# A change to a kernel

A Trainium2 kernel in Tile. Each change is traced through the code before it is run; then its result is given, and at the end why.

## The inputs

From the reference program:

~~~python
D_MODEL = 1024
BATCH = 1
SEQ = 512
DEPTH = 1
DEC_BATCH = 1
DEC_SEQ = 64
PAST_LEN = 512
CHUNK = 64
N_HEADS = 16
KV_HEADS = 4
HEAD_DIM = 64
GROUP = N_HEADS // KV_HEADS
WINDOW = 128
N_WIN_CHUNKS = WINDOW // CHUNK
BAND = WINDOW + CHUNK
CONV_W = 31
D_CONV = D_MODEL
D_FF = ((8 * D_MODEL // 3 + 255) // 256) * 256
NUM_BUCKETS = 32
MAX_DISTANCE = 128
EPS = 1e-6
NEG = -1e30
Q_W = N_HEADS * HEAD_DIM
KV_W = KV_HEADS * HEAD_DIM
IN_W = Q_W + 2 * KV_W + 2 * D_CONV + 2 * D_MODEL
kernel_name = "chunk_causal_hybrid_swa_conformer_step"
_drawn_inputs = setup_inputs
def setup_inputs(seed: int = 0) -> dict:
    key = jax.random.key(seed)
    ks = jax.random.split(key, 32)
    f32 = jnp.float32
    nrm = lambda k, s, sc: jax.random.normal(k, s, f32) * sc
    return {
        "x_prompt": nrm(ks[0], (BATCH, SEQ, D_MODEL), 1.0),
        "x_sample": nrm(ks[1], (DEC_BATCH, DEC_SEQ, D_MODEL), 1.0),
        "cache_k": nrm(ks[2], (DEPTH, DEC_BATCH, WINDOW, KV_HEADS, HEAD_DIM), 1.0),
        "cache_v": nrm(ks[3], (DEPTH, DEC_BATCH, WINDOW, KV_HEADS, HEAD_DIM), 1.0),
        "cache_conv": nrm(ks[4], (DEPTH, DEC_BATCH, CONV_W - 1, D_CONV), 0.5),
        "c_prompt": nrm(ks[5], (BATCH, D_MODEL), 1.0),
        "c_sample": nrm(ks[6], (DEC_BATCH, D_MODEL), 1.0),
        "rel_table": nrm(ks[7], (NUM_BUCKETS, N_HEADS), 0.5),
        "w_ada": nrm(ks[8], (DEPTH, D_MODEL, 6 * D_MODEL), 0.5 * D_MODEL ** -0.5),
        "b_ada": nrm(ks[9], (DEPTH, 6 * D_MODEL), 0.01),
        "norm1_g": 1.0 + nrm(ks[10], (DEPTH, D_MODEL), 0.02),
        "norm2_g": 1.0 + nrm(ks[11], (DEPTH, D_MODEL), 0.02),
        "w_in": nrm(ks[12], (DEPTH, D_MODEL, IN_W), D_MODEL ** -0.5),
        "sink": nrm(ks[13], (DEPTH, N_HEADS), 0.5),
        "w_attn_out": nrm(ks[14], (DEPTH, Q_W, D_MODEL), Q_W ** -0.5),
        "dw_w": nrm(ks[15], (DEPTH, CONV_W, D_CONV), CONV_W ** -0.5),
        "dw_b": nrm(ks[16], (DEPTH, D_CONV), 0.01),
        "conv_ln_g": 1.0 + nrm(ks[17], (DEPTH, D_CONV), 0.02),
        "conv_ln_b": nrm(ks[18], (DEPTH, D_CONV), 0.01),
        "w_conv_out": nrm(ks[19], (DEPTH, D_CONV, D_MODEL), D_CONV ** -0.5),
        "w_out": nrm(ks[20], (DEPTH, D_MODEL, D_MODEL), D_MODEL ** -0.5),
        "w_ffn_up": nrm(ks[21], (DEPTH, D_MODEL, 2 * D_FF), D_MODEL ** -0.5),
        "w_ffn_down": nrm(ks[22], (DEPTH, D_FF, D_MODEL), D_FF ** -0.5),
        "final_g": 1.0 + nrm(ks[23], (D_MODEL,), 0.02),
    }
def setup_inputs(seed=0):
    import zlib
    import numpy as np
    out = dict(_drawn_inputs(seed))
    spreads = {}
    factors = {'rel_table': 5.102,
     'b_ada': 3.868,
     'norm1_g': 2.773,
     'norm2_g': 8.0,
     'sink': 64.0,
     'dw_b': 8.0,
     'conv_ln_g': 23.231,
     'conv_ln_b': 46.683,
     'final_g': 8.078}
    for name, (base, spread) in spreads.items():
        noise = np.random.default_rng([zlib.crc32(name.encode()), seed]).standard_normal(out[name].shape)
        drawn = base * np.exp(spread * noise) if base else spread * noise
        out[name] = __import__('jax').numpy.asarray(drawn.astype(out[name].dtype))
    for name, factor in factors.items():
        out[name] = (out[name] * factor).astype(out[name].dtype)
    return out
~~~

## The kernel

This version passes the check below. Parts that the changes do not touch are left out, as marked.

~~~python
import math
from contextlib import ExitStack
import numpy as np
import concourse.bass as bass
import concourse.tile as tile
from concourse import mybir
from concourse._compat import with_exitstack
from concourse.masks import make_identity
F32 = mybir.dt.float32
BF16 = mybir.dt.bfloat16
F32R = mybir.dt.float32r
AF = mybir.ActivationFunctionType
ALU = mybir.AluOpType
PSUM = bass.MemoryType.PSUM
DRAM = bass.MemoryType.DRAM
P = 128
D = 1024
KT = D // P
NS = 64
NP = 512
NT = NS + NP
CA = 320
CB = NT - CA
HALF = ((0, CA), (CA, NT))
SEG = (((0, NS, 1), (NS, CA, 0)), ((CA, NT, 0),))
HB = NT // 2
HALF2 = ((0, HB), (HB, NT))
SEG2 = (((0, NS, 1), (NS, HB, 0)), ((HB, NT, 0),))
NCH = NT // 64
DFF = 2816
FT = DFF // P
CW = 31
HIST = CW - 1
ZW = HIST + NS + HIST + NP
YW = NT + HIST
EPS = 1e-6
WINDOW = 128
BAND = WINDOW + 64
NB_KEYS = WINDOW + NT
NBLK = NB_KEYS // 64
V_N1, V_N2, V_NF, V_LG, V_LB, V_DB, V_BA, V_DW, V_SK, V_CT = 0, 8, 16, 24, 32, 40, 48, 96, 344, 352
V_W = 368
SH1, SC1, GT1, SH2, SC2, GT2 = 0, 8, 16, 24, 32, 40
N_EARLY = 4
SIDE = 5
LOADS = (0, -1, 1, 2, 3, -2, 4, 5, 6, 7)
ROW_SH = (0, 6)
ROW_AT = 4
COL_SH = tuple(k for k in range(KT) if k not in ROW_SH)
ENG = mybir.EngineType
TAPS = (2, 1, 1)
EARLY, LESS = 8, 2
FCH = ((0, 8), (8, 16), (16, 22))
N_PRE = 8
S_ORDER = (1, 6, 2, 5, 7, 3, 4)
LO_V = ((6, 7), (6, 5, 7, 3))
H2_FROM = 3
ROWS, ROWS_AT = 6, 3
N_GLU = [("g", i) if s == 0 else ("a", i) for i in range(8) for s in range(2)]
N_P0 = [("v", 0), ("k", 0)] + [("q", i) for i in range(4)]
N_P1 = [("v", 1), ("k", 1)] + [("q", 4 + i) for i in range(4)]
N_GA = [("ga", i) for i in range(8)]
N_GB = [("gb", i) for i in range(8)]
N_IN = N_GLU + N_P0 + N_P1 + N_GB[:N_EARLY] + N_GA + N_GB[N_EARLY:]
@with_exitstack
def layer_kernel(ctx: ExitStack, tc: tile.TileContext, a):
    nc = tc.nc
    cp = ctx.enter_context(tc.tile_pool(name="cp", bufs=1))
    ps = ctx.enter_context(tc.tile_pool(name="ps", bufs=1, space=PSUM))
    dr = ctx.enter_context(tc.tile_pool(name="dr", bufs=1, space=DRAM))
    def sb(shape, tag, dt=F32, bufs=1):
        return cp.tile(shape, dt, tag=tag, name=tag, bufs=bufs)
    def bank(tag):
        return ps.tile([P, 512], F32, tag=tag, name=tag)
    def bank2(tag):
        return ps.tile([P, 2, 512], F32, tag=tag, name=tag)
    vec = sb([P, V_W], "vec")
    nc.sync.dma_start(out=vec, in_=a["vec"])
    one = sb([P, P], "one")
    nc.vector.memset(one, 1.0)
    crow = []
    for g in range(2):
        t = sb([P, D], f"kv{2 + g}")
        (nc.vector if g else nc.gpsimd).memset(t, 0.0)
        nc.sync.dma_start(out=t[0:1], in_=a["crow"][:, D * g : D * g + D])
        crow.append(t)
    ident = sb([P, P], "ident")
    make_identity(nc, ident)
    ones = sb([P, P], "ones")
    nc.vector.memset(ones, 1.0 / D)
    one1 = sb([1, P], "one1")
    nc.vector.memset(one1, 1.0)
# ... lines 93 to 97 left out
    nc.vector.memset(epsc, EPS)
    def rstd_rows(out, sqs, n, mk, whole=True):
        c = {CA: 80, CB: 128, HB: 96}[n]
        m = n // c
        st = out[:c, 504 : 504 + m]
        rs = sb([P, 4], "rs", bufs=2)[:c, :m]
        dgs = []
        def zero():
            nc.tensor.matmul(st, lhsT=one1[:, :c], rhs=zc[0:1].to_broadcast([1, m]), start=True, stop=False)
        def add(sq, last):
            for j in range(m):
                nc.tensor.matmul(
                    st[:, j : j + 1], lhsT=sq[:, j * c : j * c + c], rhs=ones[:, 0:1], start=False, stop=last and j == m - 1
                )
        def root():
            nc.scalar.activation(out=rs, in_=st, func=AF.Sqrt, bias=epsc[:c])
            nc.vector.reciprocal(out=rs, in_=rs)
            dg = mk()[:c, :n].rearrange("p (j x) -> p j x", x=c)
            dgs.append(dg)
            for j in range(m):
                if j % 2:
                    nc.scalar.activation(out=dg[:, j], in_=ident[:c, :c], func=AF.Copy, scale=rs[:, j : j + 1])
                else:
                    nc.vector.tensor_scalar(out=dg[:, j], in0=ident[:c, :c], scalar1=rs[:, j : j + 1], scalar2=None, op0=ALU.mult)
        def spread():
            for j in range(m):
                nc.tensor.matmul(out[:, j * c : j * c + c], lhsT=one[:c], rhs=dgs[0][:, j], start=True, stop=True)
            return out[:, :n]
        zero()
        if not whole:
            return add, root, spread
        for i, sq in enumerate(sqs):
            add(sq, i == len(sqs) - 1)
        root()
        return spread()
    def to_psum(cbs, g, tag):
        t = bank2(tag).rearrange("p a b -> p (a b)")
        nc.scalar.copy(out=t, in_=cbs[g])
        cbs[g] = t
    def shift_split(x, o, hi, lo, f, h):
        for s0, s1, g in SEG[h]:
            xs = x[:, s0 - o : s1 - o]
            nc.scalar.activation(out=hi[:, s0:s1], in_=xs, func=AF.Identity, bias=ada[:, f, g : g + 1])
            nc.vector.scalar_tensor_tensor(
                out=lo[:, s0:s1], in0=xs, scalar=ada[:, f, g : g + 1], in1=hi[:, s0:s1].bitcast(F32),
                op0=ALU.add, op1=ALU.subtract,
            )
    def vcol(o, i):
        return vec[:, o + i : o + i + 1]
    ada = sb([P, 48, 2], "ada")
    sc_a = sb([P, 2, KT, 2], "sc_a")
    chunks = []
    for j in range(len(N_IN)):
        chunks.append((("in", j), a["w_in"][j], KT))
    chunks += [(("ao", n), a["w_ao"][n], KT) for n in range(8)]
    chunks += [(("co", n), a["w_co"][n], KT) for n in range(8)]
    chunks += [(("wo", n), a["w_o"][n], KT) for n in range(8)]
    units = []
    for i, (key, _, nk) in enumerate(chunks):
        for k0 in range(0, nk, 4):
            units.append((i, key, k0, min(4, nk - k0), None))
    def add_chunk(key, src, nk, split=True):
        chunks.append((key, src, nk))
        if split:
            for k0 in range(0, nk, 4):
                units.append((len(chunks) - 1, key, k0, min(4, nk - k0), None))
    oldest = {}
    def add_pair(i):
        for x, kind in enumerate("gu"):
            add_chunk(("f" + kind, i), a["w_up"][2 * i + x], KT, False)
        c = len(chunks) - 1
        for m in S_ORDER:
            if i < N_PRE and m < 3:
                continue
            oldest[len(units)] = c if m == 4 else c - 1
            units.append((c, ("st", i, m), 0, 4, (c, m)))
    pre0 = len(chunks)
    for i in range(N_PRE):
        add_chunk(("pre", i), a["w_up"][2 * i], KT, False)
    first_two = [x for i in range(N_PRE + 1) for x in ((i, 1), (i - 1, 2)) if 0 <= x[0] < N_PRE]
    for i, m in first_two:
        oldest[len(units)] = pre0 + max(0, i - (m == 1))
        units.append((pre0 + i, ("st", i, m), 0, 4, (pre0 + i + 1, m)))
    for c, (f0, f1) in enumerate(FCH):
        for i in range(f0, f1):
            add_pair(i)
        for h in range(2 if c == len(FCH) - 1 else 1):
            for n in range(8):
                add_chunk(("fd", n, c, h), a["w_dn"][n][:, f0:f1], f1 - f0)
    units[: 2 * SIDE] = units[0 : 2 * SIDE : 2] + units[1 : 2 * SIDE : 2]
    last_unit = {u[1]: j for j, u in enumerate(units)}
    raws, split = {}, {}
    state = {"raw": 0, "unit": 0}
    RAW, SPL = 4, 4
    hold = {}
    def load_raw():
        i = state["raw"]
        key, src, nk = chunks[i]
        t = sb([P, KT, P], "wraw", bufs=RAW)
        nc.sync.dma_start(out=t[:, :nk], in_=src)
        raws[i] = t
        state["raw"] = i + 1
    sums = {}
    def pair_source(c, m):
        if m in (1, 2):
            return raws[c - 1][:, 4 * m - 4 : 4 * m]
        if m == 4:
            return raws[c][:, 4:8]
        g0, g1, u0, u1 = (raws[c - 1 + x // 2][:, 4 * (x % 2) : 4 * (x % 2) + 4] for x in range(4))
        def total(op, x, y):
            t = pair_sum()
            op(out=t, in0=x, in1=y)
            return t
        if m == 6:
            sums[c, 5] = total(nc.vector.tensor_add, u0, u1)
            sums[c, 6] = total(nc.vector.tensor_sub, sums[c, 5], g0)
        elif m == 7:
            sums[c, 7] = total(nc.vector.tensor_sub, g0, u0)
        elif m == 3:
            sums[c, 3] = total(nc.vector.tensor_sub, g1, sums[c, 6])
        return sums[c, m]
    n_sum = [0]
    def pair_sum():
        n_sum[0] += 1
        return ft([P, 4, P], f"wx{n_sum[0] % 4}")
    def split_unit():
        i, key, k0, n, pair = units[state["unit"]]
        while state["raw"] <= i:
            load_raw()
        src = pair_source(*pair) if pair else raws[i][:, k0 : k0 + n]
        where = hold.get((key, k0))
        if where is None:
            hi = sb([P, 4, P], "whi", F32R, bufs=SPL)[:, :n]
            lo = sb([P, 4, P], "wlo", F32R, bufs=SPL)[:, :n]
        else:
            hi, lo = where()
        nc.scalar.copy(out=hi, in_=src)
        last = key[0] == "fd" and key[2] == len(FCH) - 1
        eng = nc.vector if last or (pair and pair[1] in LO_V[key[1] >= FCH[0][1]]) else nc.gpsimd
        eng.tensor_sub(out=lo, in0=src, in1=hi.bitcast(F32))
        split[key, k0] = (hi, lo)
        state["unit"] += 1
    def weights(key, ahead=2):
        while state["unit"] <= min(len(units) - 1, last_unit[key] + ahead):
            split_unit()
        most = units[last_unit[key]][0] + 1 + RAW
        if state["unit"] < len(units):
            most = min(most, oldest.get(state["unit"], units[state["unit"]][0]) + RAW)
        while state["raw"] < min(len(chunks), most):
            load_raw()
        def w(k, whole=False):
            hi, lo = split[key, k // 4 * 4]
            return hi.rearrange("p k n -> p (k n)") if whole else (hi[:, k % 4], lo[:, k % 4])
        return w
    def mm3(out, w, k, xh, xl, first, last, again=False):
        hi, lo = w(k)
        nc.tensor.matmul(out, lhsT=hi, rhs=xh, start=first, stop=False, skip_group_check=again)
        nc.tensor.matmul(out, lhsT=hi, rhs=xl, start=False, stop=False, skip_group_check=again)
        nc.tensor.matmul(out, lhsT=lo, rhs=xh, start=False, stop=last, skip_group_check=again)
    mmtags = {"l": ["m0", "m1"], "i": 0}
    def mmbank():
        l = mmtags["l"]
        mmtags["i"] += 1
        return bank(l[mmtags["i"] % len(l)])
    def gemm(key, xs, halves=(0, 1)):
        out = []
        for h in halves:
            w = weights(key, 1 + h)
            b = mmbank()
            n = HALF[h][1] - HALF[h][0]
            for k in range(KT):
                xh, xl = xs(k, h)
                mm3(b[:, :n], w, k, xh, xl, k == 0, k == KT - 1)
            out.append(b[:, :n])
        return out
    with tc.tile_pool(name="sp", bufs=1) as sp:
        def st(shape, tag, dt=F32, bufs=1):
            return sp.tile(shape, dt, tag=tag, name=tag, bufs=bufs)
        wat = {}
        def load_wat(k):
            if k % 4 < 2:
                q = sb([P, 2, D], f"qa{2 + k % 4}")
                t = [q[:, 0], q[:, 1].rearrange("p (i n) -> p i n", n=P)]
            else:
# ... lines 282 to 289 left out
        def load_first(k0):
            for i in range(SIDE):
                nc.sync.dma_start(out=raws[i][:, k0 : k0 + 4], in_=a["w_in"][i][:, k0 : k0 + 4])
        def in_pair(tags):
            return tuple(sb([P, 4, P], t, F32R) for t in tags)
        def in_kv(j):
            t = sb([P, 2, 4, P], f"kv{j}", F32R)
            return t[:, 0], t[:, 1]
        for i in range(SIDE):
            raws[i] = sb([P, KT, P], "wraw", bufs=RAW) if i < 3 else st([P, KT, P], f"wraw{i}")
            if i < 4:
                hold[chunks[i][0], 4] = lambda i=i: in_kv(4 + i)
            else:
                hold[chunks[i][0], 0] = lambda: in_pair(("z4", "z5"))
                hold[chunks[i][0], 4] = lambda: in_pair(("z6", "z7"))
        state["raw"] = SIDE
        xt = []
        for q in range(2):
            t = sb([P, 4, NT], f"qa{q}")
            for j in range(4):
                nc.sync.dma_start(out=t[:, j], in_=a["xT"][:, 4 * q + j])
# ... lines 311 to 316 left out
        FULL = ((0, NS, 1), (NS, NT, 0))
        cdram = dr.tile([2, D], F32, tag="cdram", name="cdram")
# ... lines 319 to 328 left out
        def ada_cols(out, wt, cbt, dumps, gs=(0, 1)):
            for g in gs:
                nc.vector.scalar_tensor_tensor(
                    out=dumps[g], in0=wt, scalar=1.0, in1=cbt[g], op0=ALU.mult, op1=ALU.mult,
                    accum_out=out[:, g : g + 1],
                )
        def scales(which, src, bias, norm, k0, k1):
            for k in range(k0, k1):
                nc.vector.scalar_tensor_tensor(
                    out=sc_a[:, which, k], in0=src[:, k], scalar=bias[:, k : k + 1],
                    in1=vcol(norm, k).to_broadcast([P, 2]), op0=ALU.add, op1=ALU.mult,
                )
        def ada_col(k):
            if k in ROW_SH:
                return
            for i in range(KT):
                nc.tensor.matmul(
                    cols[:, 2 * k : 2 * k + 2], lhsT=wat[k][1][:, i], rhs=ct[:, i], start=i == 0, stop=i == KT - 1
                )
        def make_t(k):
            for s0, s1, g in FULL:
                nc.vector.scalar_tensor_tensor(
                    out=xt[k][:, s0:s1], in0=xt[k][:, s0:s1], scalar=sc_a[:, 0, k, g : g + 1],
                    in1=rstd[:, s0:s1], op0=ALU.mult, op1=ALU.mult,
                )
        def shift(k):
            f = SH1 + k
            src = cols[:, 2 * k : 2 * k + 2]
            if k in ROW_SH:
                src = ada[:, f]
                if k == 0:
                    ada_cols(src, wat[k][1], cbs, dumps)
            if k == 0:
                nc.vector.tensor_scalar_add(out=ada[:, f], in0=src, scalar1=vcol(V_BA, f))
            else:
                nc.scalar.activation(out=ada[:, f], in_=src, func=AF.Identity, bias=vcol(V_BA, f))
        def scale(k):
            if k == 0:
                nc.vector.tensor_scalar(
                    out=sc_a[:, 0, k], in0=sc1[:, k], scalar1=vcol(V_N1, k), scalar2=bsn[:, k : k + 1],
                    op0=ALU.mult, op1=ALU.add,
                )
                return
            nc.scalar.activation(
                out=sc_a[:, 0, k], in_=sc1[:, k], func=AF.Identity, scale=vcol(V_N1, k), bias=bsn[:, k : k + 1]
            )
        def row(k, g):
            if k < KT:
                ada_cols(sc1[:, k], wat[k][0], cbs, dumps, (g,))
# ... lines 378 to 394 left out
        def kpass(k, i):
            first, last = k == 0 and i == 0, k == KT - 1 and i == 2
            for h, (c0, c1) in enumerate(HALF):
                for t in range(SIDE):
                    if accs[t][h] is None:
                        continue
                    w = split[chunks[t][0], k // 4 * 4][1 if i == 1 else 0][:, k % 4]
                    x = hl[k] if i == 2 else hh[k]
                    nc.tensor.matmul(
                        accs[t][h], lhsT=w, rhs=x[:, c0:c1], start=first and h == 0, stop=last and (h == 0 or t % 2 == 1)
                    )
        with tc.manual_schedule(engines={ENG.PE, ENG.DVE, ENG.Activation, ENG.Pool}):
# ... lines 407 to 411 left out
            def broadcast(g):
                t = bank2("cva" if g else "sa")
                for j in range(2):
                    nc.tensor.matmul(
                        t[:, j], lhsT=one, rhs=crow[g][:, 512 * j : 512 * j + 512], start=True, stop=True
                    )
                nc.scalar.activation(out=cb[:, g], in_=t.rearrange("p a b -> p (a b)"), func=AF.Silu)
# ... lines 419 to 439 left out
            def keep_up(n):
                for _ in range(n):
                    nc.tensor.matmul(idle, lhsT=zr.to_broadcast([P, P]), rhs=zr.to_broadcast([P, 512]), start=True, stop=True)
            keep_up(6)
            parts_ = [rstd_rows(outs[h], None, c1 - c0, lambda h=h: sb([P, CA], f"gbr{1 - h}" if h else "lsum"), False) for h, (c0, c1) in enumerate(HALF)]
# ... lines 445 to 481 left out
    def hx(k, h):
        c0, c1 = HALF[h]
        return hh[k][:, c0:c1], hl[k][:, c0:c1]
# ... lines 485 to 492 left out
    ap_ = mid.enter_context(tc.tile_pool(name="ap", bufs=1))
    def at(shape, tag, dt=F32, bufs=1):
        return ap_.tile(shape, dt, tag=tag, name=tag, bufs=bufs)
    Z_P = 2 * HIST + NS
    sgs = {}
    def evac_g(h, b):
        c0, c1 = HALF[h]
        if h == 0:
            sgs[0] = at([P, NT], "sv")
        nc.scalar.activation(out=sgs[0][:, c0:c1], in_=b, func=AF.Sigmoid)
    def evac_a(i, h, b):
        z, s = zt[i], sgs[0]
        if h == 0:
            nc.vector.tensor_mul(out=z[:, HIST : HIST + NS], in0=b[:, :NS], in1=s[:, :NS])
            nc.vector.tensor_mul(out=z[:, Z_P : Z_P + CA - NS], in0=b[:, NS:CA], in1=s[:, NS:CA])
            nc.gpsimd.tensor_copy(out=ncv[:, i, 1], in_=z[:, NS : NS + HIST])
        else:
            nc.vector.tensor_mul(out=z[:, Z_P + CA - NS : ZW], in0=b, in1=s[:, CA:NT])
            nc.gpsimd.tensor_copy(out=ncv[:, i, 0], in_=z[:, ZW - HIST : ZW])
            if i:
                pending.append(i)
    pending, active = [], []
    cvtags = {"l": ["cva", "sa"]}
    def run_bg(n, first=None):
        for x in range(n):
            while pending and len(active) < len(cvtags["l"]):
# ... lines 519 to 534 left out
    def conv_done(i, acc):
        nc.scalar.copy(out=zt[i][:, 0:NS], in_=acc[:, 0:NS])
        nc.scalar.copy(out=zt[i][:, NS:NT], in_=acc[:, NS + HIST : YW])
        done.append(i)
        if len(done) == 2:
            ln["sum"] = sb([P, NT], "lsum")
            nc.gpsimd.tensor_add(out=ln["sum"], in0=zt[done[0]][:, :NT], in1=zt[i][:, :NT])
        elif len(done) > 2:
            nc.gpsimd.tensor_add(out=ln["sum"], in0=ln["sum"], in1=zt[i][:, :NT])
    ln = {}
    def conv_tap(i, j, tag):
        if j == 0:
            cvt[i] = bank2(tag)
        acc = cvt[i].rearrange("p a b -> p (a b)")[:, :YW]
        src = zt[i][:, j : j + YW]
        w = vcol(V_DW, i * CW + j)
        if j == 0:
            nc.vector.tensor_scalar(out=acc, in0=src, scalar1=w, scalar2=vcol(V_DB, i), op0=ALU.mult, op1=ALU.add)
        else:
            nc.vector.scalar_tensor_tensor(out=acc, in0=src, scalar=w, in1=acc, op0=ALU.mult, op1=ALU.add)
        if j == CW - 1:
            conv_done(i, acc)
    pbg = []
    def run_pbg(n):
        for _ in range(min(n, len(pbg))):
            pbg.pop(0)()
    def pool_tap(i, j):
        src = zt[i][:, j : j + YW]
# ... lines 563 to 580 left out
    rbd = dr.tile([16, 64 * 255], F32, tag="rbd", name="rbd")
# ... lines 582 to 594 left out
    def proj(kind, i, halves=(0, 1)):
        for h in halves:
            products(kind, i, h)()
# ... lines 598 to 626 left out
    def gbs(i):
        return 4 + (i // 2 + 2) % 4
# ... lines 629 to 644 left out
    def load_bias(p):
        out = []
        for u in range(2):
            t = at([P, 2, BAND], f"bias{u}", bufs=2)
            for i in range(2):
                for s in range(2):
                    hd = (2 * p + s) * 4 + 2 * u + i
                    src = rbd[hd, 63 : 63 + 254 * 64].rearrange("(q r) -> q r", r=254)[:, :BAND]
                    nc.sync.dma_start(out=t[64 * i : 64 * i + 64, s], in_=src)
            out.append(t)
        return out
# ... lines 656 to 668 left out
    def put_k(p, src, c0):
        n = src.shape[-1]
        for s in range(2):
            r = slice(64 * s, 64 * s + 64)
            dst = kh[p][r, s, c0 : c0 + n]
            nc.scalar.copy(out=dst, in_=src[r])
            nc.vector.tensor_sub(out=kl[p][r, s, c0 : c0 + n], in0=src[r], in1=dst.bitcast(F32))
    def put_v(p, src, b0, n, compact=False):
        for s in range(2):
            r = slice(64 * s, 64 * s + 64)
            x = src[r] if compact else src[r, :, 64 * s : 64 * s + 64]
            dst = vh[p][r, b0 : b0 + n, 64 * s : 64 * s + 64]
            nc.scalar.copy(out=dst, in_=x)
            nc.vector.tensor_sub(out=vl[p][r, b0 : b0 + n, 64 * s : 64 * s + 64], in0=x, in1=dst.bitcast(F32))
    def evac_kv_out(t, p, h, b):
        if h == 0:
            nc.scalar.copy(out=t[:, p, 0:64], in_=b[:, 0:64])
        else:
            nc.scalar.copy(out=t[:, p, 64:192], in_=b[:, CB - 128 : CB])
    def evac_k(p, h, b):
        put_k(p, b, WINDOW + HALF[h][0])
        evac_kv_out(ko, p, h, b)
    vds = {}
    def evac_v(p, h, b):
        if h == 0:
            vds[0] = at([P, NCH, 2, 64], "sv")
        vd = vds[0]
        c0, c1 = HALF[h][0] // 64, HALF[h][1] // 64
        nc.scalar.copy(
            out=vd[:, c0:c1],
            in_=b.rearrange("p (c t) -> p c t", t=64).unsqueeze(2).to_broadcast([P, c1 - c0, 2, 64]),
        )
        evac_kv_out(vo, p, h, b)
        for c in range(c0, c1, 4):
            late.append(lambda wait=False, c=c, n=min(4, c1 - c): turn_v(p, vd, c, n, wait))
    late = []
    def turn_v(p, vd, c, n, wait):
        t = bank("s3")
        for x in range(n):
            nc.tensor.transpose(t[:, x * P : (x + 1) * P], vd[:, c + x].rearrange("p a b -> p (a b)"), ident)
        put = lambda: put_v(p, t[:, : n * P].rearrange("p (c x) -> p c x", x=P), 2 + c, n)
        return put if wait else put()
    def evac_q(j, h, b):
        p, i = j // 4, j % 4
        c0, c1 = HALF[h]
        src = b.rearrange("p (c t) -> p c t", t=64)
        dh = qh[p][:, c0 // 64 : c1 // 64, i]
        nc.scalar.activation(out=dh, in_=src, func=AF.Copy, scale=-0.125)
        nc.vector.scalar_tensor_tensor(
            out=ql[p][:, c0 // 64 : c1 // 64, i], in0=src, scalar=-0.125, in1=dh.bitcast(F32),
            op0=ALU.mult, op1=ALU.subtract,
        )
    def chunk_range(ch):
        b0 = 0 if ch == 0 else max(3, ch)
        j0 = 0 if ch <= 0 else max(0, 3 - ch)
        return b0, j0
    biases, sps, probs, pts = {}, {}, {}, {}
    def scores(p, ch, u):
        b0, j0 = chunk_range(ch)
# ... lines 728 to 752 left out
    def normalise(p, ch, u):
        _, j0 = chunk_range(ch)
        e, den = probs[u]
        pn = at([P, 3, 2, 64], "pn", bufs=2)
        nc.vector.reciprocal(out=den, in_=den)
        for x in range(2):
            nc.gpsimd.tensor_scalar(
                out=pn[:, j0:3, x], in0=e[:, x, j0 * 64 : BAND].rearrange("p (j t) -> p j t", t=64),
                scalar1=den[:, x : x + 1], scalar2=0.0, op0=ALU.mult, op1=ALU.add,
            )
        probs[u] = pn
    def transposes(p, ch, u):
        _, j0 = chunk_range(ch)
        if u == 0:
            pts[0] = bank2("sa").rearrange("p a b -> p (a b)")[:, : 3 * 256].rearrange("p (j u x) -> p j u x", u=2, x=P)
        for j in range(j0, 3):
            nc.tensor.transpose(pts[0][:, j, u], probs[u][:, j].rearrange("p a b -> p (a b)"), ident)
    def parts(ch):
        _, j0 = chunk_range(ch)
        pt = pts[0]
        ph = at([P, 3, 2, P], "ph", F32R)
        pl = at([P, 3, 2, P], "pl", F32R)
        nc.scalar.copy(out=ph[:, j0:3], in_=pt[:, j0:3])
        nc.vector.tensor_sub(out=pl[:, j0:3], in0=pt[:, j0:3], in1=ph[:, j0:3].bitcast(F32))
        return ph, pl
    def values(p, ch, ph, pl):
        b0, j0 = chunk_range(ch)
# ... lines 780 to 787 left out
        src = o.rearrange("p (i t) -> p i t", t=64)
        nc.scalar.copy(out=qh[p][:, ch], in_=src)
# ... lines 790 to 813 left out
    with tc.manual_schedule(engines={ENG.PE, ENG.DVE, ENG.Activation, ENG.Pool}):
# ... lines 815 to 840 left out
        for i in range(N_EARLY):
            j = gbs(i)
            if i % 2 == 0:
                sigs[j] = sb([P, 2, NT], f"kv{j}")
            nc.scalar.activation(out=sigs[j][:, i % 2], in_=gbr[i][:, :NT], func=AF.Sigmoid)
        for i in range(8):
            g = sigs[i // 2][:, i % 2]
            nc.scalar.activation(out=g, in_=g, func=AF.Sigmoid)
    nc.sync.dma_start(out=a["o_k"], in_=ko)
    nc.sync.dma_start(out=a["o_v"], in_=vo)
    nc.sync.dma_start(out=a["o_conv"], in_=ncv)
    run_pbg(len(pbg))
    mid.close()
    with tc.tile_pool(name="lp", bufs=1) as lp:
        def lt(shape, tag, dt=F32, bufs=1):
            return lp.tile(shape, dt, tag=tag, name=tag, bufs=bufs)
# ... lines 857 to 861 left out
        ada_todo = []
        for j, f in enumerate([GT1 + k for k in range(8)] + [SH2 + k for k in range(8)] + [SC2 + k for k in range(8)]):
            ada_todo.append((KT + len(ROW_SH) + j, f))
        def ada_bg(wait=None):
            j, f = ada_todo.pop(0)
            t = lt([P, D], "wat2", bufs=2)
            if wait is not None:
                nc.vector.tensor_copy(out=t[:, 0:1], in_=wait[:, 0:1])
            nc.sync.dma_start(out=t, in_=a["w_ada_n"][j])
            ada_cols(ada[:, f], t, cbs, [dump2, dump2])
            nc.vector.tensor_scalar_add(out=ada[:, f], in0=ada[:, f], scalar1=vcol(V_BA, f))
        mmtags["l"] = ["m0", "m1", "s2", "s3"]
        def ln_mean():
            mu = bank2("sa")
            for h, (c0, c1) in enumerate(HALF):
                nc.tensor.matmul(mu[:, h, : c1 - c0], lhsT=ones, rhs=ln["sum"][:, c0:c1], start=True, stop=True)
            ln["mu"] = mu
        def ln_center(i):
            for h, (c0, c1) in enumerate(HALF):
                nc.vector.tensor_sub(out=zt[i][:, c0:c1], in0=zt[i][:, c0:c1], in1=ln["mu"][:, h, : c1 - c0])
            tag = {0: "lsum", 4: "gbr1", 5: "gbr2", 7: "gbr0"}.get(i)
            q = sb([P, NT], tag) if tag else lt([P, NT], "ltmp", bufs=2)
            nc.scalar.activation(out=q, in_=zt[i][:, :NT], func=AF.Square)
            if i in (0, 4):
                ln.setdefault("sq", []).append(q)
            else:
                (nc.gpsimd if i > 4 else nc.vector).tensor_add(out=ln["sq"][-1], in0=ln["sq"][-1], in1=q)
            if i == 7:
                nc.gpsimd.tensor_add(out=ln["sq"][0], in0=ln["sq"][0], in1=ln["sq"].pop())
        def ln_rstd():
            var = bank2("cva")
            ln["r"] = [
                rstd_rows(var[:, h], [t[:, c0:c1] for t in ln["sq"]], c1 - c0, lambda: lt([P, NT], "ltmp", bufs=2))
                for h, (c0, c1) in enumerate(HALF)
            ]
        ch_, cl_ = [None] * 8, [None] * 8
        def ln_out(i):
            ch_[i], cl_[i] = sb([P, NT], f"h{i}", F32R), sb([P, NT], f"h{8 + i}", F32R)
            z = zt[i][:, :NT]
            for h, (c0, c1) in enumerate(HALF):
                nc.vector.tensor_mul(out=z[:, c0:c1], in0=z[:, c0:c1], in1=ln["r"][h])
            g = lt([P, NT], "ltmp", bufs=2)
            nc.scalar.activation(out=g, in_=z, func=AF.Sigmoid, scale=vcol(V_LG, i), bias=vcol(V_LB, i))
            nc.vector.tensor_scalar(out=z, in0=z, scalar1=vcol(V_LG, i), scalar2=vcol(V_LB, i), op0=ALU.mult, op1=ALU.add)
            nc.vector.tensor_mul(out=g, in0=g, in1=z)
            nc.scalar.copy(out=ch_[i], in_=g)
            nc.vector.tensor_sub(out=cl_[i], in0=g, in1=ch_[i].bitcast(F32))
        def att(k, h):
            p, i = k // 4, k % 4
            c0, c1 = HALF[h]
            return qh[p][:, c0 // 64 : c1 // 64, i], ql[p][:, c0 // 64 : c1 // 64, i]
# ... lines 913 to 919 left out
        ln_rstd()
        to_psum(cbs, 0, "sa")
        for _ in range(ROWS):
            ada_bg()
        for n in range(8):
            b = gemm(("ao", n), att)
            g = sigs[n // 2][:, n % 2]
            for h, (c0, c1) in enumerate(HALF):
                nc.vector.tensor_mul(out=g[:, c0:c1], in0=b[h], in1=g[:, c0:c1])
            ln_out(n)
        for i in range(8):
            if len(ada_todo) > 16:
                ada_bg(zt[ROWS_AT] if i < 2 else None)
        def cx(k, h):
            c0, c1 = HALF[h]
            return ch_[k][:, c0:c1], cl_[k][:, c0:c1]
        mq = [sb([P, 4, NT], f"qa{i}", F32R) for i in range(4)]
        mh = [mq[k // 4][:, k % 4] for k in range(8)]
        ml = [mq[2 + k // 4][:, k % 4] for k in range(8)]
        def in_kv(j, part):
            if part == 0:
                kvw[j] = [sb([P, 2, 4, P], f"kv{2 * j + x}", F32R) for x in range(2)]
            return kvw[j][0][:, part], kvw[j][1][:, part]
        kvw = {}
        for j in range(4):
            for part in range(2):
                hold[("wo", 2 + j), 4 * part] = lambda j=j, part=part: in_kv(j, part)
        to_psum(cbs, 1, "cva")
        for n in range(8):
            b = gemm(("co", n), cx)
            ya = sigs[n // 2][:, n % 2]
            g = sigs[gbs(n)][:, n % 2]
            for h, (c0, c1) in enumerate(HALF):
                nc.vector.tensor_mul(out=g[:, c0:c1], in0=b[h], in1=g[:, c0:c1])
                m = lt([P, CA], "ltmp", bufs=2)
                nc.vector.tensor_add(out=m[:, : c1 - c0], in0=ya[:, c0:c1], in1=g[:, c0:c1])
                nc.scalar.copy(out=mh[n][:, c0:c1], in_=m[:, : c1 - c0])
                nc.vector.tensor_sub(out=ml[n][:, c0:c1], in0=m[:, : c1 - c0], in1=mh[n][:, c0:c1].bitcast(F32))
            for _ in range(2):
                if ada_todo:
                    ada_bg()
        scales(1, ada[:, SC2 : SC2 + 8], one[:, 0:8], V_N2, 0, 8)
    fp = ctx.enter_context(tc.tile_pool(name="fp", bufs=1))
    def ft(shape, tag, dt=F32, bufs=1):
        if tag.startswith("gbr"):
            return sb(shape, tag, dt)
        return fp.tile(shape, dt, tag=tag, name=tag, bufs=bufs)
    def tt():
        return ft([P, HB], "t", bufs=12)
    xtags = ["wx0", "wx1", "wx2", "wx3", "gbr0", "gbr1", "gbr2", "f21"]
    for j in range(2):
        for part in range(2):
            tg = xtags[4 * j + 2 * part : 4 * j + 2 * part + 2]
            hold[("wo", 6 + j), 4 * part] = lambda tg=tg: tuple(ft([P, 4, P], t, F32R) for t in tg)
    x1 = []
    for k in range(8):
        t = sb([P, NT], f"z{k}")
        nc.sync.dma_start(out=t, in_=a["xT"][:, k])
        x1.append(t)
    def mx(k, h):
        c0, c1 = HALF2[h]
        return mh[k][:, c0:c1], ml[k][:, c0:c1]
    def residual(n, h, b, kind, ssq=None):
        c0, c1 = HALF2[h]
        for s0, s1, g in SEG2[h]:
            nc.vector.scalar_tensor_tensor(
                out=x1[n][:, s0:s1], in0=b[:, s0 - c0 : s1 - c0], scalar=ada[:, kind + n, g : g + 1],
                in1=x1[n][:, s0:s1], op0=ALU.mult, op1=ALU.add,
            )
        if ssq is None:
            return
        q = sb([P, CA], ("ko", "vo")[h])[:, :HB] if n == 0 else tt()
        nc.scalar.activation(out=q, in_=x1[n][:, c0:c1], func=AF.Square)
        if n % 7 == 0:
            ssq.append(q)
        else:
            nc.gpsimd.tensor_add(out=ssq[0], in0=ssq[0], in1=q)
    def half_rstd(h, ssq, tag):
        return rstd_rows(bank(tag), ssq, HB, lambda: sb([P, CA], "lsum"))
    def product(out, w, xs, n, first=True):
        for k in range(n):
            mm3(out, w, k, *xs(k), first and k == 0, k == n - 1, not first)
    half = lambda t: (t[:, :HB], t[:, HB:])
    parts_of = {}
    for j in range(4):
        for m, i in ((1, j), (2, 4 + j), (6, 8 + j), (5, 12 + j)):
            parts_of[m, j] = half(sb([P, NT], f"h{i}", F32R))
    for x, m in enumerate((7, 3, 4)):
        for j in range(4):
            if j % 2 == 0:
                kvt = sb([P, 4, HB], f"kv{2 * x + j // 2}", F32R)
            parts_of[m, j] = (kvt[:, 2 * (j % 2)], kvt[:, 2 * (j % 2) + 1])
    n_part = [0]
    def make_parts(m, j, src):
        hi, lo = parts_of[m, j]
        nc.scalar.copy(out=hi, in_=src)
        (nc.gpsimd if m in (7, 4) else nc.vector).tensor_sub(out=lo, in0=src, in1=hi.bitcast(F32))
    def make_h2(k, h, r, x):
        c0, c1 = HALF2[h]
        for s0, s1, g in SEG2[h]:
            nc.vector.scalar_tensor_tensor(
                out=x[:, s0 - c0 : s1 - c0], in0=x1[k][:, s0:s1], scalar=sc_a[:, 1, k, g : g + 1],
                in1=r[:, s0 - c0 : s1 - c0], op0=ALU.mult, op1=ALU.mult,
            )
        for s0, s1, g in SEG2[h]:
            xs = x[:, s0 - c0 : s1 - c0]
            nc.scalar.activation(out=xs, in_=xs, func=AF.Identity, bias=ada[:, SH2 + k, g : g + 1])
    def wo(n, h):
        w = weights(("wo", n), 1 + h)
        b = mmbank()[:, :HB]
        product(b, w, lambda k: mx(k, h), KT)
        return b
    mmtags["l"] = ["m0", "m1", "s2", "s3"]
    r2, ssqs = [None, None], [[], []]
    b0 = ft([P, 8, HB], "b0")
    for n in range(8):
        residual(n, 0, wo(n, 0), GT1, ssqs[0])
    for n in range(8):
        residual(n, 1, wo(n, 1), GT1, ssqs[1])
        if n == H2_FROM - 1:
            r2[0] = half_rstd(0, ssqs[0], "cva")
        if n >= H2_FROM:
            k = n - H2_FROM
            make_h2(k, 0, r2[0], b0[:, k])
            make_parts(1 + k // 4, k % 4, b0[:, k])
    r2[1] = half_rstd(1, ssqs[1], "sa")
    for k in range(8 - H2_FROM, 8):
        make_h2(k, 0, r2[0], b0[:, k])
        make_parts(1 + k // 4, k % 4, b0[:, k])
    def st_product(out, i, m, first, ahead=2):
        product(out, weights(("st", i, m), ahead), lambda j: parts_of[m, j], 4, first)
    early = {}
    ones_ = [sb([P, 4, HB], f"kv{6 + x}") for x in range(2)]
    for i, m in first_two:
        if m == 1:
            early[i] = [bank(("m0", "m1", "s2", "s3")[i % 4])[:, :HB], ones_[i // 4][:, i % 4]]
        bk, t = early[i]
        st_product(bk, i, m, m == 1)
        if m == 1:
            nc.scalar.copy(out=t, in_=bk)
        else:
            early[i] = t, tt()
            nc.scalar.activation(out=early[i][1], in_=bk, func=AF.Silu)
    b1 = [sb([P, 8, HB], f"qa{x}") for x in (1, 3)]
    h01, h11 = (lambda j: b1[0][:, j]), (lambda j: b1[1][:, j])
    t1, t2 = (lambda j: b1[0][:, 4 + j]), (lambda j: b1[1][:, 4 + j])
    for j in range(4):
        make_h2(j, 1, r2[1], h01(j))
        make_h2(4 + j, 1, r2[1], h11(j))
        nc.vector.tensor_sub(out=t1(j), in0=h01(j), in1=b0[:, j])
        nc.vector.tensor_sub(out=t2(j), in0=h11(j), in1=t1(j))
        make_parts(6, j, t2(j))
    for j in range(4):
        make_parts(5, j, t1(j))
    for j in range(4):
        nc.vector.tensor_sub(out=h01(j), in0=h11(j), in1=h01(j))
        make_parts(7, j, h01(j))
    for j in range(4):
        make_parts(3, j, h11(j))
    for j in range(4):
        nc.vector.tensor_sub(out=t2(j), in0=b0[:, 4 + j], in1=t2(j))
        make_parts(4, j, t2(j))
    cb3 = {}
    def gate_start():
        for g in range(2):
            cb3[g] = sb([P, KT, P], "wraw", bufs=RAW).rearrange("p k n -> p (k n)")
            nc.sync.dma_start(out=cb3[g], in_=cdram[g].partition_broadcast(P))
            to_psum(cb3, g, ("cva", "sa")[g])
    dump3 = sb([P, D], "lsum", BF16)
    def gate_row(k):
        t = sb([P, KT, P], "wraw", bufs=RAW).rearrange("p k n -> p (k n)")
        nc.sync.dma_start(out=t, in_=a["w_ada_n"][KT + len(ROW_SH) + 24 + k])
        ada_cols(ada[:, GT2 + k], t, cb3, [dump3, dump3])
        nc.vector.tensor_scalar_add(out=ada[:, GT2 + k], in0=ada[:, GT2 + k], scalar1=vcol(V_BA, GT2 + k))
    acts = {}
    def up(i):
        c1, c6, c5, c7 = (bank(t)[:, :HB] for t in ("m0", "m1", "s2", "s3"))
        def six():
            st_product(c6, i, 6, True)
        if i < N_PRE:
            u, sil = early[i]
            six()
        else:
            u, sil = tt(), tt()
            st_product(c1, i, 1, True)
            nc.scalar.copy(out=u, in_=c1)
            six()
            st_product(c1, i, 2, False)
            nc.scalar.activation(out=sil, in_=c1, func=AF.Silu)
        x = i % 8
        if x % 4 == 0:
            fq[:] = [sb([P, 4, NT], f"qa{x // 4 + 2 * y}", F32R) for y in range(2)]
        acts[i] = hi, lo = fq[0][:, x % 4], fq[1][:, x % 4]
        def act(t, bk, s):
            s0, s1 = HALF2[t]
            nc.vector.tensor_mul(out=bk, in0=bk, in1=s)
            nc.scalar.copy(out=hi[:, s0:s1], in_=bk)
            nc.vector.tensor_sub(out=lo[:, s0:s1], in0=bk, in1=hi[:, s0:s1].bitcast(F32))
        nc.vector.tensor_add(out=u, in0=c6, in1=u)
        st_product(c5, i, 5, True)
        v = tt()
        nc.vector.tensor_add(out=v, in0=c5, in1=u)
        st_product(c7, i, 7, True)
        nc.vector.tensor_add(out=v, in0=c7, in1=v)
        st_product(c5, i, 3, False)
        nc.vector.tensor_add(out=c5, in0=c5, in1=u)
        nc.scalar.activation(out=c5, in_=c5, func=AF.Silu)
        st_product(c7, i, 4, False)
        act(1, c5, v)
        nc.vector.tensor_add(out=c7, in0=c7, in1=u)
        act(0, c7, sil)
    fq = [None, None]
    n_dn = [0]
    def down(out, n, c, h, k0=0, k1=None, wh=0):
        f0, f1 = FCH[c]
        k1 = f1 - f0 if k1 is None else k1
        w = weights(("fd", n, c, wh), 2)
        s0, s1 = HALF2[h]
        for k in range(k0, k1):
            hi, lo = acts[f0 + k]
            mm3(out, w, k, hi[:, s0:s1], lo[:, s0:s1], k == 0, k == f1 - f0 - 1)
    for c in range(len(FCH) - 1):
        for i in range(*FCH[c]):
            up(i)
        mmtags["i"] = 3
        if c == 0:
            yt = [ft([P, 8, HB], "b0"), *(sb([P, 4, HB], f"kv{6 + x}") for x in range(2))]
            ysum = [[yt[0][:, n] for n in range(8)], [yt[1 + n // 4][:, n % 4] for n in range(8)]]
            gate_start()
        for n in range(8):
            for h in range(2):
                b = mmbank()[:, :HB]
                down(b, n, c, h)
                if c == 0:
                    nc.scalar.copy(out=ysum[h][n], in_=b)
                else:
                    nc.vector.tensor_add(out=ysum[h][n], in0=b, in1=ysum[h][n])
                    residual(n, h, ysum[h][n], GT2)
            if c == 0:
                gate_row(n)
    c = len(FCH) - 1
    for i in range(*FCH[c]):
        up(i)
    mmtags["i"] = 3
    ssqs = [[], []]
    for n in range(8):
        b = mmbank()[:, :HB]
        down(b, n, c, 0)
        residual(n, 0, b, GT2, ssqs[0])
    rst = [rstd_rows(bank(("cva", "sa")[h]), None, HB, lambda: tt(), False) for h in range(2)]
    def stats(h, i):
        rst[h][0](ssqs[h][i], i == 1)
    for n in range(7):
        b = mmbank()[:, :HB]
        down(b, n, c, 1, wh=1)
        residual(n, 1, b, GT2, ssqs[1])
        if n == 0:
            stats(0, 0)
            stats(0, 1)
            rst[0][1]()
        if n == 1:
            r = rst[0][2]()
            for k in range(8):
                nc.vector.scalar_tensor_tensor(
                    out=x1[k][:, :HB], in0=x1[k][:, :HB], scalar=vcol(V_NF, k), in1=r, op0=ALU.mult, op1=ALU.mult,
                )
                nc.sync.dma_start(out=a["o_y"][:, k, :HB], in_=x1[k][:, :HB])
    b = mmbank()[:, :HB]
    weights(("fd", 7, c, 1))
    with tc.manual_schedule(engines={ENG.PE, ENG.DVE, ENG.Activation, ENG.Pool}):
        nc.scalar.activation(out=sb([P, 4], "rs", bufs=2)[:, 0:1], in_=ssqs[1][0][:, 0:1], func=AF.Sqrt)
        for k in range(5, 7):
            nc.scalar.activation(out=x1[k][:, HB:], in_=x1[k][:, HB:], func=AF.Copy, scale=vcol(V_NF, k))
        down(b, 7, c, 1, wh=1)
        stats(1, 0)
        residual(7, 1, b, GT2, ssqs[1])
        stats(1, 1)
        rst[1][1]()
        r = rst[1][2]()
        y = sb([P, 8, HB], "qa1")
        for k in (0, 1, 2, 3, 4, 7):
            nc.vector.scalar_tensor_tensor(
                out=y[:, k], in0=x1[k][:, HB:], scalar=vcol(V_NF, k), in1=r, op0=ALU.mult, op1=ALU.mult,
            )
            if k == 0:
                rc = tt()
                nc.scalar.copy(out=rc, in_=r)
                for j in range(5, 7):
                    nc.gpsimd.tensor_mul(out=y[:, j], in0=x1[j][:, HB:], in1=rc)
            for k0, k1 in {0: [(0, 1)], 2: [(1, 3), (5, 7)], 4: [(3, 5)], 7: [(7, 8)]}.get(k, []):
                nc.sync.dma_start(out=a["o_y"][:, k0:k1, HB:], in_=y[:, k0:k1])
def rel_buckets():
    rel = np.arange(256, dtype=np.int64) - (WINDOW + 63)
    nb, max_exact = 16, 8
    n = np.abs(rel)
    nf = np.maximum(n, 1).astype(np.float32)
    large = max_exact + (
        np.log(nf / np.float32(max_exact)) / np.float32(math.log(128 / max_exact)) * np.float32(nb - max_exact)
    ).astype(np.int32)
    large = np.minimum(large, nb - 1)
    return np.where(rel > 0, nb, 0) + np.where(n < max_exact, n, large)
def kernel(**inputs):
# ... lines 1222 to 1226 left out
    def tiles(w):
        k, n = w.shape
        return cont(w.reshape(k // P, P, n // P, P).transpose(2, 1, 0, 3))
    def cols(v):
        return v.reshape(-1, P).T
# ... lines 1232 to 1245 left out
    fts = [SC1 + k for k in range(KT)] + [SH1 + k for k in ROW_SH]
    fts += [f + k for f in (GT1, SH2, SC2, GT2) for k in range(8)]
    w_ada_n = cont(np.stack([w_ada[:, P * f : P * f + P].T for f in fts]))
    c = cat([x["c_prompt"], x["c_sample"]], axis=0)
# ... lines 1250 to 1269 left out
    ckv_tail = cat([ck[64:].reshape(64, 256), cv[64:].reshape(64, 256)], axis=1)
    onehot = (rel_buckets()[None, :] == np.arange(32)[:, None]).astype(np.float32)
    arrays = {
        "vec": vec, "crow": c.reshape(1, 2 * D), "xT": xT, "w_ada_k": w_ada_k, "w_ada_n": w_ada_n,
# ... lines 1274 to 1282 left out
    }
    nc = bacc.Bacc("TRN2", target_bir_lowering=False, num_devices=1, dynamic_dma_scratch_size=2048)
    aps = {}
    for k, v in arrays.items():
        aps[k] = nc.dram_tensor(k, v.shape, mybir.dt.from_np(v.dtype), kind="ExternalInput").ap()
    for k, s in outs.items():
        aps[k] = nc.dram_tensor(k, s, F32, kind="ExternalOutput").ap()
    with tile.TileContext(nc, schedule_with_timeline_sim=True) as tc:
        layer_kernel(tc, aps)
    r = run_bass_kernel_spmd(nc, [arrays], core_ids=[0]).results[0]
# ... lines 1293 to 1295 left out
    def kv(o, old):
        t = np.asarray(o).transpose(2, 1, 0).reshape(192, 4, 64)
        new_s = cat([old.reshape(64, 4, 64), t[:64]], axis=0)
        return cont(t[64:])[None, None], new_s[None, None]
    kp, ks = kv(r["o_k"], tail[:, :256])
    vp, vs = kv(r["o_v"], tail[:, 256:])
    return (
        cont(y[NS:])[None], cont(y[:NS])[None], kp, vp, cont(conv[0])[None, None],
        ks, vs, cont(conv[1])[None, None],
    )
~~~

## The check

Each version is built for the chip and then run in the instruction-level simulator with its race detector on. The run must end, and the outputs must be finite and agree with the reference within bounds. A version can fail by a data race, a semaphore race, a deadlock, NaN or inf, wrong values, a read of memory that it has not written, or a refusal by the build. The simulator fills memory that was never written with NaN and refuses most reads of bytes that still belong to an earlier tile. Tile gives a tile its slot at its first write; tiles of one tag take their slots in the order in which the code first writes them, while other ready work may be reordered; a deadlock over slots is found when the kernel is built. The race detector takes semaphore waits and drains, with what follows from them, as order. Queue order serves between TensorE's matmuls and transposes, except in the row-tile case below; on another engine it does not order a compute instruction's write after an earlier compute instruction's read, whatever the distance. It also counts as data races, when nothing orders them, two engines on one PSUM bank and 32-partition quadrant, reads included; two matmuls from different row tiles of one tiling mode into one bank and quadrant; and two Pool instructions in which different Q7 cores both read or both write the same 16 partitions, the cores being counted from each operand's start partition. A wait on an engine's compute instruction covers its earlier compute instructions. Most reads of SBUF or PSUM bytes last written under another tensor's name are refused, padding included.

## Change 1, to the kernel above

~~~diff
--- before.py
+++ after.py
@@ -53,7 +53,7 @@
 FCH = ((0, 8), (8, 16), (16, 22))
 N_PRE = 8
 S_ORDER = (1, 6, 2, 5, 7, 3, 4)
-LO_V = ((6, 7), (6, 5, 7, 3))
+LO_V = ((6, 7), (6, 5, 7))
 H2_FROM = 3
 ROWS, ROWS_AT = 6, 3
 N_GLU = [("g", i) if s == 0 else ("a", i) for i in range(8) for s in range(2)]
@@ -204,15 +204,15 @@
         if m == 4:
             return raws[c][:, 4:8]
         g0, g1, u0, u1 = (raws[c - 1 + x // 2][:, 4 * (x % 2) : 4 * (x % 2) + 4] for x in range(4))
-        def total(op, x, y):
-            t = pair_sum()
+        def total(op, x, y, tag=None):
+            t = bank(tag).rearrange("p (k n) -> p k n", n=P) if tag else pair_sum()
             op(out=t, in0=x, in1=y)
             return t
         if m == 6:
             sums[c, 5] = total(nc.vector.tensor_add, u0, u1)
-            sums[c, 6] = total(nc.vector.tensor_sub, sums[c, 5], g0)
+            sums[c, 6] = total(nc.vector.tensor_sub, sums[c, 5], g0, "cva")
         elif m == 7:
-            sums[c, 7] = total(nc.vector.tensor_sub, g0, u0)
+            sums[c, 7] = total(nc.vector.tensor_sub, g0, u0, "sa")
         elif m == 3:
             sums[c, 3] = total(nc.vector.tensor_sub, g1, sums[c, 6])
         return sums[c, m]
@@ -1009,18 +1009,26 @@
             if j % 2 == 0:
                 kvt = sb([P, 4, HB], f"kv{2 * x + j // 2}", F32R)
             parts_of[m, j] = (kvt[:, 2 * (j % 2)], kvt[:, 2 * (j % 2) + 1])
-    n_part = [0]
-    def make_parts(m, j, src):
+    def make_parts(m, j, src, shift=None):
         hi, lo = parts_of[m, j]
-        nc.scalar.copy(out=hi, in_=src)
-        (nc.gpsimd if m in (7, 4) else nc.vector).tensor_sub(out=lo, in0=src, in1=hi.bitcast(F32))
-    def make_h2(k, h, r, x):
+        if shift is None:
+            nc.scalar.copy(out=hi, in_=src)
+            nc.vector.tensor_sub(out=lo, in0=src, in1=hi.bitcast(F32))
+            return
+        nc.scalar.activation(out=hi, in_=src, func=AF.Identity, bias=shift)
+        nc.vector.scalar_tensor_tensor(
+            out=lo, in0=src, scalar=shift, in1=hi.bitcast(F32), op0=ALU.add, op1=ALU.subtract
+        )
+    def scale_h2(k, h, r, x):
         c0, c1 = HALF2[h]
         for s0, s1, g in SEG2[h]:
             nc.vector.scalar_tensor_tensor(
                 out=x[:, s0 - c0 : s1 - c0], in0=x1[k][:, s0:s1], scalar=sc_a[:, 1, k, g : g + 1],
                 in1=r[:, s0 - c0 : s1 - c0], op0=ALU.mult, op1=ALU.mult,
             )
+    def make_h2(k, h, r, x):
+        c0, c1 = HALF2[h]
+        scale_h2(k, h, r, x)
         for s0, s1, g in SEG2[h]:
             xs = x[:, s0 - c0 : s1 - c0]
             nc.scalar.activation(out=xs, in_=xs, func=AF.Identity, bias=ada[:, SH2 + k, g : g + 1])
@@ -1042,7 +1050,6 @@
             k = n - H2_FROM
             make_h2(k, 0, r2[0], b0[:, k])
             make_parts(1 + k // 4, k % 4, b0[:, k])
-    r2[1] = half_rstd(1, ssqs[1], "sa")
     for k in range(8 - H2_FROM, 8):
         make_h2(k, 0, r2[0], b0[:, k])
         make_parts(1 + k // 4, k % 4, b0[:, k])
@@ -1050,35 +1057,51 @@
         product(out, weights(("st", i, m), ahead), lambda j: parts_of[m, j], 4, first)
     early = {}
     ones_ = [sb([P, 4, HB], f"kv{6 + x}") for x in range(2)]
-    for i, m in first_two:
-        if m == 1:
-            early[i] = [bank(("m0", "m1", "s2", "s3")[i % 4])[:, :HB], ones_[i // 4][:, i % 4]]
-        bk, t = early[i]
-        st_product(bk, i, m, m == 1)
-        if m == 1:
-            nc.scalar.copy(out=t, in_=bk)
-        else:
-            early[i] = t, tt()
-            nc.scalar.activation(out=early[i][1], in_=bk, func=AF.Silu)
-    b1 = [sb([P, 8, HB], f"qa{x}") for x in (1, 3)]
-    h01, h11 = (lambda j: b1[0][:, j]), (lambda j: b1[1][:, j])
-    t1, t2 = (lambda j: b1[0][:, 4 + j]), (lambda j: b1[1][:, 4 + j])
-    for j in range(4):
-        make_h2(j, 1, r2[1], h01(j))
-        make_h2(4 + j, 1, r2[1], h11(j))
-        nc.vector.tensor_sub(out=t1(j), in0=h01(j), in1=b0[:, j])
-        nc.vector.tensor_sub(out=t2(j), in0=h11(j), in1=t1(j))
-        make_parts(6, j, t2(j))
-    for j in range(4):
-        make_parts(5, j, t1(j))
-    for j in range(4):
-        nc.vector.tensor_sub(out=h01(j), in0=h11(j), in1=h01(j))
-        make_parts(7, j, h01(j))
-    for j in range(4):
-        make_parts(3, j, h11(j))
-    for j in range(4):
-        nc.vector.tensor_sub(out=t2(j), in0=b0[:, 4 + j], in1=t2(j))
-        make_parts(4, j, t2(j))
+    def early_products(todo):
+        for i, m in todo:
+            if m == 1:
+                early[i] = [bank(("m0", "m1", "s2", "s3")[i % 4])[:, :HB], ones_[i // 4][:, i % 4]]
+            bk, t = early[i]
+            st_product(bk, i, m, m == 1)
+            if m == 1:
+                nc.scalar.copy(out=t, in_=bk)
+            else:
+                early[i] = t, tt()
+                nc.scalar.activation(out=early[i][1], in_=bk, func=AF.Silu)
+    x01, x11 = (sb([P, 4, HB], f"qa{x}") for x in (1, 3))
+    sh2 = lambda k: ada[:, SH2 + k, 0:1]
+    dsh = sb([P, 4], "rs", bufs=2)
+    nc.vector.tensor_sub(out=dsh, in0=ada[:, SH2 + 4 : SH2 + 8, 0], in1=ada[:, SH2 : SH2 + 4, 0])
+    with tc.manual_schedule(engines={ENG.PE}):
+        add, root, spread = rstd_rows(bank("sa"), None, HB, lambda: sb([P, CA], "lsum"), False)
+        early_products(first_two[:1])
+        for x, sq in enumerate(ssqs[1]):
+            add(sq, x == len(ssqs[1]) - 1)
+        root()
+        early_products(first_two[1:2])
+        r = spread()
+        for j in range(4):
+            scale_h2(j, 1, r, x01[:, j])
+            scale_h2(4 + j, 1, r, x11[:, j])
+        for j in range(4):
+            tj = bank2(("cva", "sa")[j % 2])
+            t1, t2 = tj[:, 0, :HB], tj[:, 1, :HB]
+            nc.vector.scalar_tensor_tensor(
+                out=t1, in0=x01[:, j], scalar=sh2(j), in1=b0[:, j], op0=ALU.add, op1=ALU.subtract
+            )
+            nc.vector.scalar_tensor_tensor(
+                out=t2, in0=x11[:, j], scalar=sh2(4 + j), in1=t1, op0=ALU.add, op1=ALU.subtract
+            )
+            make_parts(6, j, t2)
+            make_parts(5, j, t1)
+            nc.vector.tensor_sub(out=t2, in0=b0[:, 4 + j], in1=t2)
+            nc.vector.scalar_tensor_tensor(
+                out=t1, in0=x11[:, j], scalar=dsh[:, j : j + 1], in1=x01[:, j], op0=ALU.add, op1=ALU.subtract
+            )
+            make_parts(7, j, t1)
+            make_parts(3, j, x11[:, j], sh2(4 + j))
+            make_parts(4, j, t2)
+        early_products(first_two[2:])
     cb3 = {}
     def gate_start():
         for g in range(2):
~~~

### Trace

1. The hunks in order.
- `LO_V`: for pairs i ≥ 8 the `lo` subtraction of m=3 moves from VectorE to GpSimd.
- `total` takes a tag: `sums[c, 6]` goes to PSUM tag "cva", `sums[c, 7]` to tag "sa", both viewed [P, 4, 128] fp32. Only m=5 and m=3 sums remain on "wx".
- `make_parts`: `lo` always on VectorE, optional `shift`; `scale_h2` split out of `make_h2`.
- `r2[1] = half_rstd(1, ...)` removed.
- `early_products`, tiles `x01`/`x11` on "qa1"/"qa3", `dsh` on "rs", a block with PE in manual order, `t1`/`t2` in `bank2` "cva"/"sa".

2. Does GpSimd meet a PSUM operand? In `split_unit`, `eng` is VectorE when `pair[1] in LO_V[...]`. Both tuples still hold 6 and 7, so the PSUM sums are read by `nc.scalar.copy` and VectorE. For m=3 the source is `sums[c, 3]`, an untagged `pair_sum()` tile in SBUF. m=5 for i < 8 reads "wx". `make_parts` no longer names GpSimd. All legal.

3. Two PSUM tensor inputs on VectorE? The Trainium skill, "PSUM — Partial Sum Buffer", allows one at most.
- `t1`: `x01`, `b0`, none.
- `t2`: `x11` and `t1`, one.
- `tensor_sub(out=t2, in0=b0[:, 4 + j], in1=t2)`: one.
- Second `t1`: `x11`, `x01`, none.
- `lo`: `src` in PSUM, `hi` in SBUF.
- `sums[c, 3]`: `g1` and `sums[c, 6]`, one.
All PSUM writes are fp32, each sum 2048 B, one bank.

4. Values. `SEG2[1]` is `((HB, NT, 0),)`, so g = 0 and `sh2(k) = ada[:, SH2 + k, 0:1]` is the old bias.
- t1 = x01 + sh(j) − b0[j] = h01 − b0[j], part 5.
- t2 = x11 + sh(4+j) − t1 = h11 − t1, part 6.
- b0[4+j] − t2, part 4.
- x11 + dsh − x01 with dsh = sh(4+j) − sh(j), which is h11 − h01, part 7.
- x11 + sh(4+j), part 3; `lo` = (src + shift) − hi.
All five match. The overwrites of `t1` and `t2` follow their readers in program order on the same tile, and Tile adds those waits, also between ScalarE and VectorE on one bank.

5. Slot "rs", two buffers. HB = 288, c = 96, m = 3. The earlier `rs` of `r2[0]` is finished by its `dg` writes. `dsh` takes a slot and lives to j = 3. The `rs` of `root()` takes the other and needs only the `r2[0]` one released, which does not depend on `dsh`. The next "rs" tiles come at the kernel's end. `ada[:, SH2:SH2+8]` is written by `ada_bg` before `fp` opens.

6. Slots "sa" and "cva" inside the block.
- "sa": stats tile R, last read by the eight `scale_h2` calls, then tj(1), tj(3).
- "cva": `r2[0]`, last read by `make_h2(7, 0, ...)`, then tj(0), tj(2).
All reads of `r` precede the j loop, so tj(1) waits on nothing later than itself. The tj releases depend on VectorE and ScalarE and on the `parts_of` slots "h8".."h15" and "kv0".."kv5", freed by the "co" and "wo" matmuls, all written earlier on PE. "qa1" and "qa3" are freed by the last `wo`. In `spread()`, `start=True` writes columns 0..287 of R after `st` (504..506) has been read. PE order zero, (0,1), adds, (1,1), spread has no backward wait: `ssqs[1]` comes from `residual`, ahead of the block.

7. Do PSUM sums get allocated inside the block? `first_two` is (0,1), (1,1), (0,2), (2,1), (1,2), …, (7,1), (6,2), (7,2), 16 units. The next units are (st,0,6), (st,0,5), (st,0,7), (st,0,3), (st,0,4). With `ahead=2`, product (6,2) splits (st,0,6) and (7,2) splits (st,0,5). Both lie in `first_two[2:]`, after tj(3). Before the j loop only units up to (2,1) are split. Tag order holds: tj(2), then sum6(0) on "cva". Its `hi` needs a "whi" slot four units back, (6,1), read by an earlier PE matmul.

8. Steady state, pair i. Order on "cva": sum6(i) is read by its split and by sum3(i), then sum6(i+1). In units 1, 6, 2, 5, 7, 3, 4 the m=3 unit precedes the next pair's m=6. "sa": sum7(i) is read only by its split. No overlap. "wx" rotates sum5, sum3 over four tags and has more slack than before. The "wraw" readers are unchanged.

9. Does `gate_start` collide? It puts `cb3[0]` on "cva" and `cb3[1]` on "sa" through `to_psum`, held until `gate_row(7)`. Unit order around it: (st,7,4), then 16 units ("fd", n, 0, 0), then (st,8,1), (st,8,6).
- `up(7)` looks ahead only to the two units of fd n=0, so sum6(7) and sum7(7) have all readers written before `gate_start`.
- `down(b, 6, ...)` reaches the two units of fd 7.
- `down(b, 7, 0, 0)` has `ahead` 2 and splits (st,8,1) and (st,8,6). This writes sum6(8) on "cva" in the code before `gate_row(7)`, which still reads `cb3[0]`.

10. Is that a cycle? sum6(8) must wait for `gate_row(7)`. That needs a "wraw" slot for its `t`, four buffers in write order. Chunks: C = fd7, C+1 = fg8, C+2 = fu8, C+3 = fg9.
- At n=6, the next unit is (st,8,1) with `oldest` = C+1; `most` = min(C−1+1+4, C+5) = C+4. Chunks up to C+3 are loaded, then `gate_row(6)` allocates t6.
- At n=7, after the splits the next unit is (st,8,2), `oldest` C+1; `most` = min(C+5, C+5), so C+4 (fu9) is loaded. Then t7.
- Write order on "wraw": C, fg8, fu8, fg9, t6, fu9, t7.
- t6 takes the slot of C, freed by the fd7 splits. fu9 needs one of fg8, fu8, fg9, t6; t6 frees after `gate_row(6)`, so fu9 can land there if any free slot serves.
- t7 then needs one of fg8, fu8, fg9, fu9.

11. What frees those four?
- fg8 is read by sum6(8) (`g0`), blocked on "cva".
- fu8 is read by sum7(8) (`u0`), which needs "sa", held by `cb3[1]` until `gate_row(7)`.
- fg9 and fu9 are read by sum6(9) and sum7(9), later on the same two tags.
Every slot is held until `cb3` is released, `cb3` is released by `ada_cols` in `gate_row(7)`, and that reads t7. With strict rotation fu9 already stalls on fg8 and t7 on fu8, with the same result. In the passing code these sums sat on "wx", so fg8 and fu8 drained without `cb3`.

12. The count in step 10 depends on no "wraw" tile hidden elsewhere; `load_raw`, `gate_start` and `gate_row` are all printed, and an added tile would only tighten it. Reordering cannot help, since tiles of a tag are first written in code order and t7 is last of the seven.

13. Remaining place: the last chunk. `rst` takes "cva"/"sa" after `up(21)`, whose sums are all read by then. The removed `half_rstd` wait is replaced by the reads of `r`. PSUM size is unchanged and the "qa" tiles shrink. `kernel` is partly left out and nothing here rests on it.

14. Weighing. Operands are legal, the algebra matches and no unordered access turned up. The one fault is the slot cycle: t7 waits for "wraw", held by the raw chunks of pairs 8 and 9, whose sums wait for "cva"/"sa", held by `cb3` until t7 is read. It holds on every schedule and should be reported as a deadlock when the kernel is built, before any run.

Verdict before the run: it deadlocks (chance of passing: 6 in 100).

### Result

The version deadlocked.

~~~text
DeadlockException: Deadlock detected!
Tile sa_8553 (needed by I-8554, InstTensorTensor from kernel.py::209) is waiting for a slot of tag 'sa' (without tag= or offset=, a tile's tag is its name) of pool 'ps' (bufs=1); all of that tag's slots are held by sa_7972.
Tile cva_8450 (needed by I-8451, InstTensorTensor from kernel.py::209) is waiting for a slot of tag 'cva' (without tag= or offset=, a tile's tag is its name) of pool 'ps' (bufs=1); all of that tag's slots are held by cva_7968.
Tile wraw_8509 (needed by I-8510, InstDMACopy from kernel.py::1114) is waiting for a slot of tag 'wraw' (without tag= or offset=, a tile's tag is its name) of pool 'cp' (bufs=4); all of that tag's slots are held by wraw_8251, wraw_8318, wraw_8385, wraw_8456.
If the tiles on a line above must be live at the same time, raise bufs= for their tag or give some of them another tag.
  line 1313, in kernel: with tile.TileContext(nc, schedule_with_timeline_sim=True) as tc:
~~~

## Trying a fix

Steps 9 to 11 found it: sa_7972 and cva_7968 are `cb3`, wraw_8509 is the tile of `gate_row(7)`, and the four held "wraw" tiles are the raw chunks of pairs 8 and 9. The last `gate_row` must precede `down(b, 7, 0, 0)`; the PSUM sums can stay.

~~~diff
--- before.py
+++ after.py
@@ -1179,6 +1179,8 @@
                     nc.vector.tensor_add(out=ysum[h][n], in0=b, in1=ysum[h][n])
                     residual(n, h, ysum[h][n], GT2)
-            if c == 0:
+            if c == 0 and n < 7:
                 gate_row(n)
+                if n == 6:
+                    gate_row(7)
     c = len(FCH) - 1
     for i in range(*FCH[c]):
~~~

At n=6 no unit of pair 8 is split, and "wraw" holds fg8, fu8, fg9 and one row tile. The row of `gate_row(7)` reuses the slot that `gate_row(6)` frees. `cb3` is then released before sum6(8) and sum7(8), and fu9 follows into the freed row slot. No tile or byte is added. What remains is a fault in the PSUM sums or the Strassen parts that this deadlock hid; none shows in the printed code. Chance of passing: 86 in 100.

The patched version passed the check.

The run confirms that the deadlock is gone and no second fault was hidden, in the simulator and not on a chip. The patch cures the fault and keeps change 1; it gives up issuing the last row after the n=7 products. "must precede" is too strong: returning `sums[c, 6]` and `sums[c, 7]` to the "wx" tags would also cut the cycle, undoing that hunk. No hunk was tested alone.

## Why change 1 failed

The rule comes from the message and the check's description: a tile waits until a slot of its tag is released, and tiles of a tag are first written in code order. In the passing kernel the sums sat on the "wx" tags, so fg8 and fu8 drained without `cb3`. The cycle is in the code's own slot use.

On a chip. The build stops while the instructions are being ordered, so no program exists and nothing reaches a chip.

The trace in hindsight. Steps 9 to 11 decided it, by the right cause. Four details are false.
- Step 7, "four units back, (6,1)": unit 16 minus four is unit 12, (5,2).
- Step 10, "C, fg8, fu8, fg9, t6, fu9, t7": the order is C, t3, fg8, t4, fu8, t5, fg9, t6, fu9, t7.
- Step 11, "fu9 already stalls on fg8 and t7 on fu8": four back, fg9 meets fg8, fu9 meets fu8, t7 meets t5.
- Step 12, "last of the seven": last of ten.

The message likely settles step 10's doubt: any free slot serves, since a "wraw" tile numbered after cva_8450 holds one. Step 10's "t6 takes the slot of C" is also not settled: when fg9 and t6 are first written, fg8 and fu8 hold two slots, so fg9 and t6 take the slots of C and t5 in either order. The cycle is the same both ways.

To carry over. When a change moves short-lived tiles onto a single-buffer tag that a long-lived tile also uses, follow the look-ahead loads across that tile's lifetime. Count whether its last reader can still get a slot of every tag it needs while the moved tiles wait.
